# A change to a kernel

A Trainium2 kernel in raw Bass. Each change is traced through the code before it is run; then its result is given, and at the end why.

## The inputs

From the reference program:

~~~python
D_MODEL = 1024
BATCH = 1
SEQ = 512
DEPTH = 1
DEC_BATCH = 8
DEC_SEQ = 1
PAST_LEN = 256
PAGE_SIZE = 128
D_HEAD = 64
A_GROUPS = 3
A_HEADS = 4
A_WINDOWS = (128, 512, 2048)
A_DILATIONS = (1, 4, 16)
B_HEADS = 8
B_LOGIT_OFFSET = -6.0
D_FF = 2816
Q_BLOCK = 128
ALIBI_MAX_EXP = 8.0
RMS_EPS = 1e-6
kernel_name = 'hybrid_dilated_stickbreak_macaron_step'
_drawn_inputs = setup_inputs
def setup_inputs(seed: int = 0) -> dict:
    key = jax.random.key(seed)
    ks = iter(jax.random.split(key, 32))
    f32 = jnp.float32
    def normal(shape, scale):
        return scale * jax.random.normal(next(ks), shape, f32)
    def gain():
        return 1.0 + normal((DEPTH, D_MODEL), 0.05)
    n_pages = PAST_LEN // PAGE_SIZE
    n_used = DEC_BATCH * n_pages
    n_phys = (5 * n_used + 3) // 4
    wa = A_GROUPS * A_HEADS * D_HEAD
    wb = B_HEADS * D_HEAD
    w_in_cols = 3 * wa + 3 * wb + 2 * D_MODEL
    inputs = {}
    inputs['x_prompt'] = normal((BATCH, SEQ, D_MODEL), 1.0)
    inputs['x_sample'] = normal((DEC_BATCH, DEC_SEQ, D_MODEL), 1.0)
    inputs['cache_a1_kv'] = normal((DEPTH, DEC_BATCH, min(A_WINDOWS[0], PAST_LEN), 2, A_HEADS, D_HEAD), 1.0)
    inputs['cache_a2_kv'] = normal((DEPTH, DEC_BATCH, min(A_WINDOWS[1], PAST_LEN), 2, A_HEADS, D_HEAD), 1.0)
    inputs['cache_a3_kv'] = normal((DEPTH, DEC_BATCH, min(A_WINDOWS[2], PAST_LEN), 2, A_HEADS, D_HEAD), 1.0)
    inputs['cache_b_kv'] = normal((DEPTH, n_phys, PAGE_SIZE, 2, B_HEADS, D_HEAD), 1.0)
    perm = jax.random.permutation(next(ks), n_phys)
    inputs['page_table'] = perm[:n_used].reshape(DEC_BATCH, n_pages).astype(jnp.int32)
    inputs['g_ffn1_pre'] = gain()
    inputs['g_ffn1_post'] = gain()
    inputs['w1_gate'] = normal((DEPTH, D_MODEL, D_FF), D_MODEL ** -0.5)
    inputs['w1_up'] = normal((DEPTH, D_MODEL, D_FF), D_MODEL ** -0.5)
    inputs['w1_down'] = normal((DEPTH, D_FF, D_MODEL), D_FF ** -0.5)
    inputs['g_mix_pre'] = gain()
    inputs['g_mix_post'] = gain()
    inputs['w_in'] = normal((DEPTH, D_MODEL, w_in_cols), D_MODEL ** -0.5)
    inputs['b_sb'] = B_LOGIT_OFFSET + normal((DEPTH, B_HEADS), 0.5)
    inputs['p_a'] = normal((DEPTH, A_HEADS * D_HEAD, D_MODEL), (A_HEADS * D_HEAD) ** -0.5)
    inputs['p_b'] = normal((DEPTH, wb, D_MODEL), wb ** -0.5)
    inputs['w_o'] = normal((DEPTH, D_MODEL, D_MODEL), D_MODEL ** -0.5)
    inputs['g_ffn2_pre'] = gain()
    inputs['g_ffn2_post'] = gain()
    inputs['w2_gate'] = normal((DEPTH, D_MODEL, D_FF), D_MODEL ** -0.5)
    inputs['w2_up'] = normal((DEPTH, D_MODEL, D_FF), D_MODEL ** -0.5)
    inputs['w2_down'] = normal((DEPTH, D_FF, D_MODEL), D_FF ** -0.5)
    return inputs
def setup_inputs(seed=0):
    import zlib
    import numpy as np
    out = dict(_drawn_inputs(seed))
    spreads = {}
    factors = {'g_ffn2_post': 3.739}
    for name, (base, spread) in spreads.items():
        noise = np.random.default_rng([zlib.crc32(name.encode()), seed]).standard_normal(out[name].shape)
        drawn = base * np.exp(spread * noise) if base else spread * noise
        out[name] = __import__('jax').numpy.asarray(drawn.astype(out[name].dtype))
    for name, factor in factors.items():
        out[name] = (out[name] * factor).astype(out[name].dtype)
    return out
~~~

## The kernel

This version passes the check below. Parts that the changes do not touch are left out, as marked.

~~~python
from contextlib import ExitStack
import concourse.bass as bass
from concourse import mybir
F32 = mybir.dt.float32
F32R = mybir.dt.float32r
I32 = mybir.dt.int32
ALU = mybir.AluOpType
ACT = mybir.ActivationFunctionType
AX = mybir.AxisListType
P = 128
D = 1024
KD = D // P
SEQ = 512
NB = SEQ // P
DEC = 8
T = SEQ + DEC
G = 2
TG = T // G
FF = 2816
CW = 256
CH = KD * CW
UPS = FF // CW
KF = FF // P
DNS = D // CW
KC = -(-KF // KD)
DH = 64
AG, AH, BH = 3, 4, 8
WA, WB = AG * AH * DH, BH * DH
DIL = (1, 4, 16)
PAST = 256
EPS = 1e-6
SCALE = DH ** -0.5
FAR = 1e30
FFN1, QKV, GA, GB, PA, PB, WO, FFN2 = 0, 34, 49, 53, 57, 58, 60, 64
CHUNKS = 98
R_FFN1, R_QKV, R_GA, R_GB, R_PA, R_PB, R_WO, R_FFN2 = 0, 26, 41, 45, 49, 53, 57, 61
def slope(g, h):
    return 2.0 ** (-8.0 * (g * AH + h + 1) / (AG * AH))
class Placed:
    def __init__(self, nc, at):
        self.nc, self.at = nc, at
    def __call__(self, name, shape, dt=F32):
        n = 4
        for s in shape[1:]:
            n *= s
        t = self.nc.alloc_sbuf_tensor_at(name, shape, dt, offset=self.at)
        self.at += -(-n // 32) * 32
        return t
def step_program(nc, w_stream, x_t, gains_in, b_rows, consts, sample_bias, ka_cache, va_cache1,
# ... lines 50 to 54 left out
    w_hi = perm("w_hi", [P, 2, CH], F32R)
    w_lo = perm("w_lo", [P, 2, CH], F32R)
    raw = perm("raw", [P, 2, CH])
# ... lines 58 to 70 left out
    root = perm("root", [P, G, TG])
    rinv = perm("rinv", [P, G, TG])
    pg = perm("pg", [P, 2 * DEC], I32)
    ident, ones = cst[:, 0:P], cst[:, P:2 * P]
    R = perm.at
# ... lines 76 to 131 left out
    psum = [nc.alloc_psum_tensor(f"bank{i}", [P, 512], F32) for i in range(8)]
    bank = psum[0:4]
    sum_post, sum_pre = psum[4:6], psum[6:8]
    s1, s2, tb, ob = psum[4:8]
    ctx = ExitStack()
    def sem(name):
        return ctx.enter_context(nc.semaphore(name))
    with ctx:
# ... lines 140 to 142 left out
        raw_in = [sem("raw_in0"), sem("raw_in1")]
        hi_made = sem("hi_made")
        lo_made = sem("lo_made")
# ... lines 146 to 152 left out
        post_summed = sem("post_summed")
        h_sq = sem("h_sq")
        h_summed = sem("h_summed")
        root_made = sem("root_made")
        post_rinv = sem("post_rinv")
        f_scaled = sem("f_scaled")
        h_ready = sem("h_ready")
        hn_made = sem("hn_made")
        uh_made = sem("uh_made")
        u_made = sem("u_made")
        mix_in = sem("mix_in")
        mix_ready = sem("mix_ready")
        v_turned = sem("v_turned")
# ... lines 166 to 217 left out
        block = ctx.enter_context(nc.Block())
        def tg(g):
            return slice(g * TG, (g + 1) * TG)
        def out_of(b):
            return bank[b][:, 0:TG]
        def fold_view(src, n):
            return src[:].rearrange("p (t r j c) -> p t r j c", t=n, r=4 // n, c=32)
        def sample_columns(dst, r=None):
            s0 = SEQ if r is None else SEQ + 4 * r
            s1_ = T if r is None else s0 + 4
            return dst[:, 0:2 if r is None else 4, s0:s1_].rearrange("p t (r j) -> p t r j", j=4)
        def wait_chunk_used(eng, n):
            if n < FFN1 + 2 * UPS:
                eng.wait_ge(full[3], R_FFN1 + n - FFN1 + 1)
            elif n < QKV:
                r, kc = divmod(n - 2 * UPS, KC)
                if kc < KC - 1:
                    eng.wait_ge(part_used, (KC - 1) * r + kc + 1)
                else:
                    eng.wait_ge(full[3], R_FFN1 + 2 * UPS + r + 1)
            elif n < PA:
                eng.wait_ge(full[3], R_QKV + n - QKV + 1)
            elif n == PA:
                eng.wait_ge(full[3], R_PA + 4)
            elif n < WO:
                eng.wait_ge(full[3], R_PB + 2 * (n - PB) + 2)
            elif n < FFN2:
                eng.wait_ge(full[3], R_WO + n - WO + 1)
            elif n < FFN2 + 2 * UPS:
                eng.wait_ge(full[3], R_FFN2 + n - FFN2 + 1)
            else:
                r, kc = divmod(n - FFN2 - 2 * UPS, KC)
                if kc < KC - 1:
                    eng.wait_ge(part_used, (KC - 1) * (DNS + r) + kc + 1)
                else:
                    eng.wait_ge(full[3], R_FFN2 + 2 * UPS + r + 1)
        def post_root(p, g):
            return 3 + 4 * p + 2 * g if p < 2 else 11 + g
        def pre_root(q, g):
            return g + 1 if q == 0 else 4 * q + 2 * g
        def out_at(p, r, b):
            if p == 1 and r >= DNS - 2:
                return 16 + 4 * (DNS - 2) + 4 * (b // 2) + 2 * (r - DNS + 2) + b % 2
            return 16 * p + 4 * r + b
        def m2_pieces(u):
            return [3 * (u // 2), 3 * (u // 2) + 1] if u % 2 == 0 else [3 * (u // 2) + 2]
        @block.sync
        def _(sp):
            def load(n, slot, size=CH):
                src = w_stream[n] if isinstance(n, int) else w_stream[bass.ds(n, 1)].rearrange("a p c -> (a p) c")
                sp.dma_start(raw[:, slot, 0:size], src[:, 0:size]).then_inc(raw_in[slot], 16)
            def load_next(n):
                if n >= CHUNKS:
                    return
                sp.wait_ge(lo_made, n - 1)
                start = FFN1 if n < QKV else FFN2
                down = n - start - 2 * UPS
                short = down >= 0 and (n < QKV or n >= FFN2) and down % KC == KC - 1
                load(n, n % 2, (KF - KD * (KC - 1)) * CW if short else CH)
            def ffn_loads(n0):
                with sp.Fori(0, UPS - 1) as i:
                    for s in range(2):
                        sp.wait_ge(lo_made, n0 + 2 * i + 1 + s)
                        load(n0 + 2 * i + 2 + s, s)
                for n in range(n0 + 2 * UPS, n0 + 2 * UPS + DNS * KC):
                    load_next(n)
            for g in range(G):
                for s in range(4):
                    part = (slice(None), slice(2 * s, 2 * s + 2), tg(g))
                    sp.dma_start(h[part], x_t[part]).then_inc(x_in[4 * g + s], 16)
                    if g == 0 and s == 0:
                        sp.dma_start(cst[:], consts[:, 0:2 * P]).then_inc(cst_in, 16)
# ... lines 290 to 313 left out
            def store_v_sample(n, c):
                sp.wait_ge(read[3], R_QKV + c + 1)
                sp.dma_start(vs_t[:, 2 * n:2 * n + 2, :], vt[:, :, SEQ:T]).then_inc(vs_out, 16)
# ... lines 317 to 337 left out
            def page(pool_t, x, slot, sem_in):
                r = sp.value_load(pg[0:1, x:x + 1], min_val=0, max_val=kb_pool.shape[0] - 1)
                sp.dma_start(slot[:], pool_t[bass.ds(r, 1)].rearrange("a p c -> (a p) c")).then_inc(sem_in, 16)
            def load_keys_a(x):
                if x >= 4:
                    sp.wait_ge(ring_used, x - 3)
                sp.dma_start(ring[x % 4][:, 0:422], ka_cache[x]).then_inc(ring_in[x % 4], 16)
            def load_key_pages(y0, y1):
                for y in range(y0, y1):
                    if y >= 8:
                        sp.wait_ge(ring_used, y - 3)
                    page(kb_pool, y, ring[y % 4] if y >= 8 else blocks[4 + y], (ring_in[y % 4] if y >= 8 else page_in[y]))
            def load_value_pages(y0, y1):
                for y in range(y0, y1):
                    if y < 4:
                        sp.wait_ge(ring_used, 13 + y)
                    elif y == 4:
                        sp.wait_ge(va_used, 1)
                    elif y >= 12:
                        sp.wait_ge(ring_used, 17 + y - 12)
                    page(vb_pool, y, blocks[y % 12], page_in[y - 4] if 4 <= y < 12 else ring_in[y % 4])
# ... lines 359 to 388 left out
            for g in range(G):
                for s in range(4):
                    part = (slice(None), slice(2 * s, 2 * s + 2), tg(g))
                    sp.wait_ge(h_ready, 16 + 4 * g + s + 1)
                    sp.dma_start(y_t[part], h[part]).then_inc(stored, 16)
            sp.wait_ge(stored, 8 * 16)
            sp.wait_ge(ka_out, 48)
# ... lines 396 to 400 left out
        def _(pool):
            def lo(n, slot):
                pool.wait_ge(hi_made, n + 1)
                pool.tensor_tensor(w_lo[:, slot, :], raw[:, slot, :], w_hi[:, slot, :].bitcast(F32),
                                   ALU.subtract).then_inc(lo_made, 1)
            def los(n0, n1):
                for n in range(n0, n1):
                    lo(n, n % 2)
            def scale_f(p, g):
                pool.wait_ge(post_rinv, 2 * p + g + 1)
                for s in range(2, 4):
                    part = f[:, 2 * s:2 * s + 2, tg(g)]
                    pool.tensor_tensor(part, part, rinv[:, g:g + 1, :].to_broadcast([P, 2, TG]),
                                       ALU.mult).then_inc(f_scaled, 1)
            def boundary(p, n):
                scale_f(p, 0)
                if n < CHUNKS:
                    lo(n, 0)
                    lo(n + 1, 1)
                scale_f(p, 1)
            with pool.Fori(0, QKV // 2) as i:
                lo(2 * i, 0)
                lo(2 * i + 1, 1)
            boundary(0, QKV)
            pool.wait_ge(full[3], R_QKV)
            pool.memset(qz_a[:], 0.0).then_inc(pool_own, 1)
            pool.memset(qz_b[:], 0.0).then_inc(pool_own, 1)
            los(QKV + 2, QKV + 5)
            los(QKV + 5, QKV + 8)
            pool.wait_ge(read[3], R_QKV + 6)
            pool.tensor_copy(k_self[:], k_a[:, :, SEQ:T]).then_inc(pool_own, 1)
            los(QKV + 8, QKV + 13)
            los(QKV + 13, GB + 1)
            pool.wait_ge(pool_own, 3)
            for b in range(DEC):
                if b == 4:
                    lo(GB + 1, 0)
                pool.wait_ge(ring_in[b % 4], 16 * (b // 4 + 1))
                for g, col in enumerate((128, 193, 210)):
                    dst = ring[b % 4][:, 0:422].rearrange("p (t k) -> p t k", t=2)
                    pool.tensor_copy(dst[:, :, col], k_self[:, 2 * g:2 * g + 2, b]).then_inc(self_in, 1)
            los(GB + 2, FFN2)
            boundary(1, FFN2)
            with pool.Fori(0, (CHUNKS - FFN2 - 2) // 2) as i:
                lo(2 * i + FFN2 + 2, 0)
                lo(2 * i + FFN2 + 3, 1)
            boundary(2, CHUNKS)
        @block.scalar
        def _(act):
            def hi_copy(slot):
                act.activation(w_hi[:, slot, :], raw[:, slot, :], ACT.Copy).then_inc(hi_made, 1)
            def hi(n):
                if n >= CHUNKS:
                    return
                act.wait_ge(raw_in[n % 2], 16 * (n // 2 + 1))
                if n >= 2:
                    wait_chunk_used(act, n - 2)
                hi_copy(n % 2)
            def square_h(q, g):
                for t in range(KD):
                    c = 16 * q + 8 * g + t
                    if q == 0:
                        act.wait_ge(x_in[4 * g + t // 2], 16)
                    else:
                        act.wait_ge(h_ready, 8 * (q - 1) + 4 * g + t // 2 + 1)
                    if c >= 4:
                        act.wait_ge(h_summed, c - 3)
                    act.activation(sqh[t % 4], h[:, t, tg(g)], ACT.Square).then_inc(h_sq, 1)
            def warm_sqrt():
                act.activation(warm[:], eps[:], ACT.Sqrt)
            def take_root(src, summed, count, g):
                act.wait_ge(summed, count)
                act.activation(root[:, g, :], src[g][:, 0:TG], ACT.Sqrt, bias=eps[:, 0:1],
                               scale=1.0 / D).then_inc(root_made, 1)
            def u_top(q, g):
                for t in range(KD):
                    if t % 2 == 0:
                        act.wait_ge(hn_made, 8 * q + 4 * g + t // 2 + 1)
                    act.activation(u_hi[:, t, tg(g)], f[:, t, tg(g)], ACT.Copy,
                                   scale=gain[:, 2 * q, t:t + 1]).then_inc(uh_made, 1)
            def square_out(p, r0, r, b):
                act.wait_ge(full[b], r0 + r + 1)
                if r:
                    act.wait_ge(acc_added, out_at(p, r - 1, b) + 1)
                elif p:
                    act.wait_ge(acc_added, out_at(p - 1, DNS - 1, b) + 1)
                act.activation(sqa[:, b, :], out_of(b), ACT.Square).then_inc(post_sq, 1)
            def next_group(q, read_out):
                read_out(0)
                read_out(1)
                warm_sqrt()
                square_h(q, 1)
                take_root(sum_pre, h_summed, 16 * q + 16, 1)
                u_top(q, 1)
                read_out(2)
                read_out(3)
            def boundary(p, r0, n, read_out):
                for r in range(DNS - 2 if p == 1 else DNS - 1, DNS):
                    for b in range(2):
                        square_out(p, r0, r, b)
                take_root(sum_post, post_summed, 2 * p + 1, 0)
                if p == 1:
                    square_out(p, r0, DNS - 2, 2)
                    square_out(p, r0, DNS - 2, 3)
                hi(n)
                if p < 2:
                    square_h(p + 1, 0)
                square_out(p, r0, DNS - 1, 2)
                if p < 2:
                    take_root(sum_pre, h_summed, 16 * (p + 1) + 8, 0)
                square_out(p, r0, DNS - 1, 3)
                hi(n + 1)
                if p < 2:
                    u_top(p + 1, 0)
                take_root(sum_post, post_summed, 2 * p + 2, 1)
                if p < 2:
                    next_group(p + 1, read_out)
            def silu_out(b, r):
                act.wait_ge(full[b], r)
                act.activation(sg[:, b, :], out_of(b), ACT.Silu).then_inc(read[b], 1)
            def ffn_up(n0, r0):
                hi(n0 + 2)
                hi(n0 + 3)
                with act.Fori(1, UPS) as i:
                    for b in range(4):
                        silu_out(b, r0 + 1 + 2 * i)
                    for s in range(2):
                        act.wait_ge(raw_in[s], n0 * 8 + 32 + 16 * i)
                        act.wait_ge(full[3], r0 + 1 + s + 2 * i)
                        hi_copy(s)
            def outputs(p, r0, n0, kc, read_out):
                for r in range(DNS - 2 if p == 1 else DNS - 1):
                    n = n0 + kc * r
                    for j in range(kc - 1):
                        hi(n + j + 2)
                    for b in range(4):
                        square_out(p, r0, r, b)
                    hi(n + kc + 1)
                    if r == 0:
                        warm_sqrt()
                if p != 1:
                    hi(n0 + kc * DNS - 1)
                boundary(p, r0, n0 + kc * DNS, read_out)
            def project_out(c, b):
                g, t = divmod(b, 2)
                act.wait_ge(full[b], R_QKV + c + 1)
                kind, j = (c // 3, c % 3) if c < 9 else ((c - 9) // 2, (c - 9) % 2)
                if kind == 2:
                    v = c - 6 if c < 9 else c - 10
                    if b == 0 and v:
                        act.wait_ge(v_turned, 3 * v if v < 4 else 11)
                        act.wait_ge(vs_out, 16 * v)
                    dst, scale = vt[:, t, tg(g)], 1.0
                else:
                    dst = ((q_a, k_a) if c < 9 else (q_b, k_b))[kind][:, 2 * j + t, tg(g)]
                    scale = SCALE if kind == 0 else 1.0
                act.activation(dst, out_of(b), ACT.Copy, scale=scale).then_inc(read[b], 1)
            act.wait_ge(consts_ready, 1)
            warm_sqrt()
            square_h(0, 0)
            hi(0)
            take_root(sum_pre, h_summed, 8, 0)
            act.wait_ge(consts_ready, 3)
            u_top(0, 0)
            hi(1)
            next_group(0, lambda b: silu_out(b, R_FFN1 + 1))
            ffn_up(FFN1, R_FFN1)
            outputs(0, R_FFN1 + 2 * UPS, FFN1 + 2 * UPS, KC, lambda b: project_out(0, b))
            def spread_q(dst, src, tiles, r):
                act.wait_ge(read[3], r)
                for half in range(2):
                    rows = slice(64 * half, 64 * half + 64)
                    for i in range(tiles):
                        hd = 2 * (i % 2 if tiles == 6 else i) + half
                        act.activation(dst[rows, i, :, hd], src[rows, i, SEQ:T], ACT.Copy).then_inc(qz_made, 1)
            for c in range(9):
                for b in range(4 if c else 0):
                    project_out(c, b)
                if c == 3:
                    act.wait_ge(pool_own, 2)
                    spread_q(qz_a, q_a, 6, R_QKV + 3)
                hi(QKV + c + 2)
            def a_where(u):
                r, hd = divmod(u, AH)
                return r, hd // 2, 64 * (hd % 2)
            def a_expo(u):
                act.wait_ge(a_max, u + 1)
                act.activation(sc[:, u % 2, :], sc[:, u % 2, :], ACT.Exp, bias=stat[:, 2 + u % 2:3 + u % 2],
                               accum_out=stat[:, 4 + u % 2:5 + u % 2]).then_inc(a_exp, 1)
            def a_top(u):
                r, t, po = a_where(u)
                act.wait_ge(a_out, u + 1)
                act.activation(oa_hi[po:po + 64, t, r:SEQ:4], ob[po:po + 64, 0:P], ACT.Copy).then_inc(a_hi, 1)
            a_expo(0)
            for u in range(16):
# ... lines 596 to 602 left out
                if u >= 2:
                    act.wait_ge(a_out, u - 1)
                act.activation(p_t[:, u % 2, 0:512], tb[:], ACT.Copy).then_inc(a_pt_act, 1)
                for j in m2_pieces(u):
                    if j % 4 == 3:
# ... lines 608 to 612 left out
            def b_sigmoid(w):
                hd, i = divmod(w, NB)
                act.wait_ge(b_scored, w + 1)
                if w >= 2:
                    act.wait_ge(b_turned, w - 1)
                n = (i + 1) * P
                act.activation(beta[:, w % 2, 0:n], (s1, s2)[w % 2][:, 0:n], ACT.Sigmoid,
                               bias=bias_b[:, hd:hd + 1]).then_inc(b_beta, 1)
            def b_top(w):
                hd, i = divmod(w, NB)
                po = 64 * (hd % 2)
                act.wait_ge(b_out, w + 1)
                act.activation(ob_hi[po:po + 64, hd // 2, i * P:(i + 1) * P], ob[po:po + 64, 0:P],
                               ACT.Copy).then_inc(b_hi, 1)
            def gate_out(dst, r0, j):
                c, b = divmod(j, 4)
                act.wait_ge(full[b], r0 + c + 1)
                act.activation(dst[:, 2 * c + b % 2, tg(b // 2)], out_of(b), ACT.Sigmoid).then_inc(read[b], 1)
# ... lines 631 to 651 left out
            def fold_copy(x, src):
                act.activation(folded[x], src[:], ACT.Copy).then_inc(fold_copied, 1)
            def fold_top(x, src, dst, n):
                act.wait_ge(fold_turned, x + 1)
                for half in range(2):
                    rows = slice(64 * half, 64 * half + 64)
                    act.activation(dst[rows], fold_view(src, n)[rows, :, :, :, half], ACT.Copy).then_inc(s_hi, 1)
            for j in range(16):
# ... lines 660 to 665 left out
                if j == 7:
                    act.wait_ge(s_turned, 1)
                    turned = tb[:].rearrange("p (r n c) -> p r n c", r=2, n=2)
                    dst = pt_a.rearrange("p (r n) c -> p r n c", r=2)
                    act.activation(dst[:, :, 0, :], turned[:, :, 0, :], ACT.Copy).then_inc(s_pt, 1)
                    act.activation(dst[0:83, :, 1, :], turned[0:83, :, 1, :], ACT.Copy).then_inc(s_pt, 1)
                if j == 8:
                    act.wait_ge(ring_used, 16)
                    act.activation(s_beta.rearrange("p r k -> p (r k)"), s2[:], ACT.Sigmoid,
                                   bias=bias_b[:, BH:BH + 1]).then_inc(s_sig, 1)
                if j == 11:
                    act.wait_ge(s_turned, 2)
                    act.activation(pt_b.rearrange("p n c -> p (n c)"), ob[:], ACT.Copy).then_inc(s_pt, 1)
                    act.wait_ge(s_prob, 3)
                    fold_copy(0, s1)
# ... lines 681 to 692 left out
            def m_round(x):
                act.wait_ge(m_sum, x + 1)
                r, b = divmod(x, 4)
                act.activation(m_hi[:, 2 * r + b % 2, tg(b // 2)], m_tmp[x % 4], ACT.Copy).then_inc(m_top, 1)
            for x in range(16):
                m_round(x)
# ... lines 699 to 704 left out
        def _(dve):
            def drain():
                dve.drain()
            def u_scale(q, g):
                dve.wait_ge(root_made, pre_root(q, g))
                drain()
                dve.reciprocal(rinv[:, g, :], root[:, g, :])
                drain()
                r = rinv[:, g:g + 1, :].to_broadcast([P, 2, TG])
                for s in range(4):
                    part = slice(2 * s, 2 * s + 2)
                    dve.tensor_tensor(f[:, part, tg(g)], h[:, part, tg(g)], r, ALU.mult).then_inc(hn_made, 1)
            def u_low(q, g):
                drain()
                for t in range(KD):
                    dve.wait_ge(uh_made, 16 * q + 8 * g + t + 1)
                    dve.scalar_tensor_tensor(u_lo[:, t, tg(g)], f[:, t, tg(g)], gain[:, 2 * q, t:t + 1],
                                             u_hi[:, t, tg(g)].bitcast(F32), ALU.mult,
                                             ALU.subtract).then_inc(u_made, 1)
            def h_of(p, g):
                dve.wait_ge(root_made, post_root(p, g))
                drain()
                dve.reciprocal(rinv[:, g, :], root[:, g, :]).then_inc(post_rinv, 1)
                drain()
                for s in range(2):
                    part = f[:, 2 * s:2 * s + 2, tg(g)]
                    dve.tensor_tensor(part, part, rinv[:, g:g + 1, :].to_broadcast([P, 2, TG]), ALU.mult)
                drain()
                for s in range(4):
                    if s >= 2:
                        dve.wait_ge(f_scaled, 2 * (2 * p + g) + s - 1)
                    part = h[:, 2 * s:2 * s + 2, tg(g)]
                    dve.tensor_tensor(part, part, f[:, 2 * s:2 * s + 2, tg(g)], ALU.add).then_inc(h_ready, 1)
            def take_out(p, r, b):
                g, t = divmod(b, 2)
                dve.wait_ge(post_sq, out_at(p, r, b) + 1)
                dve.tensor_scalar(f[:, 2 * r + t, tg(g)], out_of(b), gain[:, 2 * p + 1, 2 * r + t:2 * r + t + 1],
                                  None, ALU.mult).then_inc(read[b], 1)
                if r == 0 and t == 0:
                    dve.tensor_copy(acc[:, g, :], sqa[:, b, :]).then_inc(acc_added, 1)
                else:
                    dve.tensor_tensor(acc[:, g, :], acc[:, g, :], sqa[:, b, :], ALU.add).then_inc(acc_added, 1)
                drain()
            def outputs(p):
                last = DNS - 2 if p == 1 else DNS - 1
                for r in range(last):
                    for b in range(4):
                        take_out(p, r, b)
                for r in range(last, DNS):
                    take_out(p, r, 0)
                    take_out(p, r, 1)
                h_of(p, 0)
                for r in range(last, DNS - 1):
                    take_out(p, r, 2)
                    take_out(p, r, 3)
                take_out(p, DNS - 1, 2)
                if p < 2:
                    u_scale(p + 1, 0)
                take_out(p, DNS - 1, 3)
                if p < 2:
                    u_low(p + 1, 0)
                h_of(p, 1)
                if p < 2:
                    u_scale(p + 1, 1)
                    u_low(p + 1, 1)
            def ffn_up(r0):
                with dve.Fori(0, UPS) as i:
                    for b in range(4):
                        g, t = divmod(b, 2)
                        dve.wait_ge(full[b], r0 + 2 + 2 * i)
                        x = tmp[:, b % 2, :]
                        dve.tensor_tensor(x, sg[:, b, :], out_of(b), ALU.mult).then_inc(read[b], 1)
                        drain()
                        top = hid_hi[:, bass.ds(2 * i + t, 1), tg(g)].rearrange("p a c -> p (a c)")
                        dve.tensor_copy(top, x)
                        drain()
                        low = hid_lo[:, bass.ds(2 * i + t, 1), tg(g)].rearrange("p a c -> p (a c)")
                        dve.tensor_tensor(low, x, top.bitcast(F32), ALU.subtract).then_inc(hid_made, 1)
            dve.memset(eps[:], EPS).then_inc(consts_ready, 1)
            dve.wait_ge(const_in, 48)
            for site in (1, 5):
                dve.tensor_scalar(gain[:, site, :], gain[:, site, :], 0.5, None, ALU.mult).then_inc(consts_ready, 1)
            for g in range(G):
                u_scale(0, g)
# ... lines 789 to 819 left out
            def a_norm(u):
                dve.wait_ge(a_exp, u + 1)
                dve.reciprocal(stat[:, 6 + u % 2:7 + u % 2], stat[:, 4 + u % 2:5 + u % 2])
                drain()
                dve.tensor_scalar(sc[:, u % 2, :], sc[:, u % 2, :], stat[:, 6 + u % 2:7 + u % 2], None,
                                  ALU.mult).then_inc(a_prob, 1)
            def a_low(u):
                r, hd = divmod(u, AH)
                t, po = hd // 2, 64 * (hd % 2)
                dve.wait_ge(a_hi, u + 1)
                dve.tensor_tensor(oa_lo[po:po + 64, t, r:SEQ:4], ob[po:po + 64, 0:P],
                                  oa_hi[po:po + 64, t, r:SEQ:4].bitcast(F32), ALU.subtract).then_inc(a_lo, 1)
# ... lines 832 to 861 left out
            def b_low(w):
                hd, i = divmod(w, NB)
                po = 64 * (hd % 2)
                dve.wait_ge(b_hi, w + 1)
                dst = slice(i * P, (i + 1) * P)
                dve.tensor_tensor(ob_lo[po:po + 64, hd // 2, dst], ob[po:po + 64, 0:P],
                                  ob_hi[po:po + 64, hd // 2, dst].bitcast(F32), ALU.subtract).then_inc(b_lo, 1)
# ... lines 869 to 905 left out
            def fold_low(k, src, hi_t, lo_t, n, r=None):
                for half in range(2):
                    rows = slice(64 * half, 64 * half + 64)
                    dve.wait_ge(s_hi, k + half + 1)
                    dve.tensor_tensor(sample_columns(lo_t, r)[rows], fold_view(src, n)[rows, :, :, :, half],
                                      sample_columns(hi_t, r)[rows].bitcast(F32), ALU.subtract).then_inc(s_lo, 1)
            fold_low(0, tb, oa_hi, oa_lo, 2)
            for r in range(2):
                fold_low(2 + 2 * r, (s1, s2)[r], ob_hi, ob_lo, 4, r)
            for x in range(16):
# ... lines 916 to 918 left out
                dve.wait_ge(full[b], R_PA + r + 1)
                dve.tensor_tensor(part, part, out_of(b), ALU.mult).then_inc(read[b], 1)
            drain()
            def m_low(x):
                r, b = divmod(x, 4)
                where = (slice(None), 2 * r + b % 2, tg(b // 2))
                dve.wait_ge(m_top, x + 1)
                dve.tensor_tensor(m_lo[where], m_tmp[x % 4], m_hi[where].bitcast(F32),
                                  ALU.subtract).then_inc(m_made, 1)
            for x in range(16):
                r, b = divmod(x, 4)
                where = (slice(None), 2 * r + b % 2, tg(b // 2))
                dve.wait_ge(full[b], R_PB + r + 1)
                dve.tensor_tensor(m_tmp[x % 4], gate_b[where], out_of(b), ALU.mult).then_inc(read[b], 1)
                drain()
                dve.tensor_tensor(m_tmp[x % 4], m_tmp[x % 4], gate_a[where], ALU.add).then_inc(m_sum, 1)
# ... lines 935 to 941 left out
        def _(pe):
            def product(b, slot, kw, k, cols, x_hi, x_lo, kx, first, last):
                g = b // 2
                w = w_hi[:, slot, :].rearrange("p (k c) -> p k c", k=kw)[:, k, cols]
                v = w_lo[:, slot, :].rearrange("p (k c) -> p k c", k=kw)[:, k, cols]
                hi_x, lo_x = x_hi[:, kx, tg(g)], x_lo[:, kx, tg(g)]
                pe.matmul(out_of(b), w, hi_x, start=first, stop=False)
                pe.matmul(out_of(b), w, lo_x, start=False, stop=False)
                return pe.matmul(out_of(b), v, hi_x, start=False, stop=last)
            def tile_cols(b):
                t = b % 2
                return slice(t * P, (t + 1) * P)
            def u_item(slot, b, r, q=None, part=None):
                if part != 1:
                    pe.wait_ge(read[b], r)
                for k in {None: range(KD), 0: range(KD // 2), 1: range(KD // 2, KD)}[part]:
                    if q is not None and b % 2 == 0:
                        pe.wait_ge(u_made, 16 * q + 8 * (b // 2) + k + 1)
                    mm = product(b, slot, KD, k, tile_cols(b), u_hi, u_lo, k, k == 0, k == KD - 1)
                if part != 0:
                    mm.then_inc(full[b], 1)
            def sum_h(q, g):
                for t in range(KD):
                    pe.wait_ge(h_sq, 16 * q + 8 * g + t + 1)
                    pe.matmul(sum_pre[g][:, 0:TG], ones, sqh[t % 4], start=t == 0,
                              stop=t == KD - 1).then_inc(h_summed, 1)
            def sum_out(p, g):
                pe.wait_ge(acc_added, out_at(p, DNS - 1, 2 * g + 1) + 1)
                pe.matmul(sum_post[g][:, 0:TG], ones, acc[:, g, :], start=True, stop=True).then_inc(post_summed, 1)
            def first_chunks(q, n, r):
                pe.wait_ge(lo_made, n + 1)
                u_item(n % 2, 0, r, q)
                if q:
                    sum_out(q - 1, 1)
                u_item(n % 2, 1, r, q)
                pe.wait_ge(lo_made, n + 2)
                u_item((n + 1) % 2, 0, r + 1)
                sum_h(q, 1)
                u_item((n + 1) % 2, 1, r + 1)
                for c in range(2):
                    for b in (2, 3):
                        u_item((n + c) % 2, b, r + c, None if c else q)
            def ffn_up(q, n0, r0):
                first_chunks(q, n0, r0)
                with pe.Fori(1, UPS) as i:
                    for s in range(2):
                        pe.wait_ge(lo_made, n0 + 1 + s + 2 * i)
                        for b in range(4):
                            u_item(s, b, r0 + s + 2 * i)
            def down_item(slot, b, r, kc, sums=None):
                if kc == 0:
                    pe.wait_ge(read[b], r)
                ks = min(KD, KF - KD * kc)
                for k in range(ks):
                    if k == ks // 2 and sums is not None:
                        sum_out(sums, 0)
                    mm = product(b, slot, KD, k, tile_cols(b), hid_hi, hid_lo, KD * kc + k,
                                 kc == 0 and k == 0, kc == KC - 1 and k == ks - 1)
                if kc == KC - 1:
                    mm.then_inc(full[b], 1)
                elif b == 3:
                    mm.then_inc(part_used, 1)
            def down_waits(p, n, kc):
                pe.wait_ge(lo_made, n + 1)
                made = 4 * UPS * (0 if p == 0 else 1)
                pe.wait_ge(hid_made, made + min(2 * KD * (kc + 1), 4 * UPS))
            def ffn_down(p, n0, r0):
                def chunk(slot, n, r, kc):
                    down_waits(p, n, kc)
                    for b in range(4):
                        down_item(slot, b, r, kc)
                with pe.Fori(0, DNS // 2 - 1) as i:
                    for j in range(2 * KC):
                        chunk(j % 2, n0 + j + 2 * KC * i, r0 + j // KC + 2 * i, j % KC)
                n1, r1 = n0 + 2 * KC * (DNS // 2 - 1), r0 + DNS - 2
                for j in range(2 * KC - 2):
                    chunk(j % 2, n1 + j, r1 + j // KC, j % KC)
                for j in (2 * KC - 2, 2 * KC - 1):
                    down_waits(p, n1 + j, j % KC)
                    for b in (0, 1):
                        down_item(j % 2, b, r1 + 1, j % KC)
                down_item(0, 2, r1 + 1, KC - 2, sums=p)
                down_item(0, 3, r1 + 1, KC - 2)
                down_item(1, 2, r1 + 1, KC - 1)
                if p < 2:
                    sum_h(p + 1, 0)
                down_item(1, 3, r1 + 1, KC - 1)
            pe.wait_ge(cst_in, 16)
            sum_h(0, 0)
            ffn_up(0, FFN1, R_FFN1)
            ffn_down(0, FFN1 + 2 * UPS, R_FFN1 + 2 * UPS)
            def turn_v(n):
                r = R_QKV + (6 + n if n < 3 else 10 + n)
                pe.wait_ge(read[3], r + 1)
                for t in range(2):
                    if n == 4:
                        pe.wait_ge((a_pt_act, a_lo)[t], 16)
                    elif n == 3:
                        pe.wait_ge((a_pt_act, a_lo)[t], 13 - t)
                    elif n:
                        pe.wait_ge(v_placed, 3 * n)
                    for blk in range(NB):
                        src = vt[:, t, blk:SEQ:4] if n in (1, 2) else vt[:, t, blk * P:(blk + 1) * P]
                        mm = pe.transpose((tb, ob)[t][:, blk * P:(blk + 1) * P], src, ident)
                    mm.then_inc(v_turned, 1)
            def turn_v_samples(n):
                pe.wait_ge(v_placed, 3 * n + 1)
                for t in range(2):
                    mm = pe.transpose(tb[0:DEC, t * P:(t + 1) * P], vt[:, t, SEQ:T], ident)
                mm.then_inc(v_turned, 1)
            first_chunks(1, QKV, R_QKV)
            for c in range(2, 9):
                pe.wait_ge(lo_made, QKV + c + 1)
                for b in range(4):
                    u_item((QKV + c) % 2, b, R_QKV + c)
# ... lines 1057 to 1071 left out
            def a_turn(u):
                pe.wait_ge(a_prob, u + 1)
                pe.wait_ge(a_pt_act, u)
                pe.wait_ge(v_placed, 9 + 2 * (u >= 13))
                pe.wait_ge(a_biased, 3 * min(u + 2, 16))
                for n in range(6):
                    dst = tb[:, n * P:(n + 1) * P] if n < 4 else s2[:, (n - 2) * P:(n - 1) * P]
                    mm = pe.transpose(dst, sc[:, u % 2, n * P:(n + 1) * P], ident)
                mm.then_inc(a_turned, 1)
# ... lines 1081 to 1110 left out
            def gate_item(j, part=None):
                if j % 4 == 0 and part != 1:
                    pe.wait_ge(lo_made, GA + j // 4 + 1)
                u_item((GA + j // 4) % 2, j % 4, R_GA + j // 4, part=part)
# ... lines 1115 to 1126 left out
            def b_turn(w):
                pe.wait_ge(b_weight, w + 1)
                pe.wait_ge(b_wt, w)
                for n in range(w % NB + 1):
                    mm = pe.transpose(tb[:, n * P:(n + 1) * P], beta[:, w % 2, n * P:(n + 1) * P], ident)
                mm.then_inc(b_turned, 1)
            def b_apply(w):
                hd, i = divmod(w, NB)
                po = 64 * (hd % 2)
                pe.wait_ge(b_wt, w + 1)
                pe.wait_ge(b_lo, w)
                for n in range(i + 1):
                    mm = pe.matmul(ob[po:po + 64, 0:P], v_b[:, n, hd * DH:(hd + 1) * DH],
                                   w_t[:, w % 2, n * P:(n + 1) * P], start=n == 0, stop=n == i)
                mm.then_inc(b_out, 1)
# ... lines 1142 to 1154 left out
            def sample_keys_a(x):
                pe.wait_ge(ring_in[x % 4], 16 * (x // 4 + 1))
                pe.wait_ge(self_in, 3 * (x + 1))
                slot, row, rnd = ring[x % 4], 32 * (x % 4), x // 4
                for g, (k0, k1) in enumerate(((0, 129), (129, 194), (194, 211))):
                    for t in range(2):
                        mm = pe.matmul(s1[row:row + AH, rnd * 211 + k0:rnd * 211 + k1], qz_a[:, 2 * g + t, x, :],
                                       slot[:, t * 211 + k0:t * 211 + k1], start=t == 0, stop=t == 1)
                mm.then_inc(ring_used, 1)
            def sample_keys_b(y):
                pe.wait_ge(ring_in[y % 4] if y >= 8 else page_in[y], 16 * (y // 4 + 1) if y >= 8 else 16)
                slot = ring[y % 4] if y >= 8 else blocks[4 + y]
                b, pgi = divmod(y, 2)
                row, col = 32 * (b % 4), (b // 4) * 256 + pgi * P
                for t in range(4):
                    mm = pe.matmul(s2[row:row + BH, col:col + P], qz_b[:, t, b, :], slot[:, t * P:(t + 1) * P],
                                   start=t == 0, stop=t == 3)
                mm.then_inc(ring_used if y >= 8 else page_used, 1)
            def sample_turn_a():
                pe.wait_ge(s_prob, 2)
                pe.wait_ge(b_wt, 32)
                for r in range(2):
                    pe.transpose(tb[:, 2 * r * P:(2 * r + 1) * P], s_a[:, r, 0:P], ident)
                    mm = pe.transpose(tb[0:83, (2 * r + 1) * P:(2 * r + 2) * P], s_a[:, r, P:211], ident)
                mm.then_inc(s_turned, 1)
            def sample_turn_b():
                pe.wait_ge(s_prob, 3)
                pe.wait_ge(b_lo, 32)
                for n in range(4):
                    r, pgi = divmod(n, 2)
                    mm = pe.transpose(ob[:, n * P:(n + 1) * P], s_beta[:, r, pgi * P:(pgi + 1) * P], ident)
                mm.then_inc(s_turned, 1)
# ... lines 1187 to 1215 left out
            def fold_turn(x, dst):
                pe.wait_ge(fold_copied, x + 1)
                for n in range(4):
                    mm = pe.transpose(dst[:, n * P:(n + 1) * P], folded[x][:, n * P:(n + 1) * P], ident)
                mm.then_inc(fold_turned, 1)
# ... lines 1221 to 1272 left out
            def wo_item(r, b, sums=False):
                pe.wait_ge(read[b], R_WO + r)
                for k in range(KD):
                    if k == KD // 2 and sums:
                        sum_out(1, 0)
                    mm = product(b, (WO + r) % 2, KD, k, tile_cols(b), m_hi, m_lo, k, k == 0, k == KD - 1)
                mm.then_inc(full[b], 1)
# ... lines 1280 to 1291 left out
def _chunk(w, rows, cols):
    import numpy as np
    k = (rows.stop - rows.start) // P
    c = w[rows, cols].reshape(k, P, cols.stop - cols.start).transpose(1, 0, 2).reshape(P, -1)
    if c.shape[1] < CH:
        c = np.concatenate([c, np.zeros((P, CH - c.shape[1]), c.dtype)], axis=1)
    return c
# ... lines 1299 to 1301 left out
    def ffn(wg, wu, wd):
        for j in range(UPS):
            for w in (wg, wu):
                yield _chunk(w, every, slice(j * CW, (j + 1) * CW))
        for j in range(DNS):
            for kc in range(KC):
                yield _chunk(wd, slice(kc * D, min((kc + 1) * D, FF)), slice(j * CW, (j + 1) * CW))
# ... lines 1309 to 1333 left out
def kernel(x_prompt, x_sample, cache_a1_kv, cache_a2_kv, cache_a3_kv, cache_b_kv, page_table,
# ... lines 1335 to 1354 left out
    arrays = {
# ... lines 1356 to 1359 left out
        "b_rows": np.concatenate([np.tile(b_rows, (P, 1)), np.tile(b_rows, P // BH)[:, None]], axis=1),
# ... lines 1361 to 1375 left out
    args = [nc.dram_tensor(k, a.shape, mybir.dt.from_np(a.dtype), kind="ExternalInput").ap() for k, a in arrays.items()]
    args += [nc.dram_tensor(k, s, F32, kind="ExternalOutput").ap() for k, s in outs.items()]
# ... lines 1378 to 1380 left out
    def rows_of(t):
        return t.transpose(2, 1, 0).reshape(t.shape[2], -1)
# ... lines 1383 to 1398 left out
~~~

## The check

Each version is built for the chip and then run in the instruction-level simulator with its race detector on. The run must end, and the outputs must be finite and agree with the reference within bounds. A version can fail by a data race, a semaphore race, a deadlock, NaN or inf, wrong values, a read of memory that it has not written, or a refusal by the build. The simulator fills memory that was never written with NaN and refuses most reads of bytes that still belong to an earlier tile. The race detector takes semaphore waits and drains, with what follows from them, as order. Queue order serves between TensorE's matmuls and transposes, except in the row-tile case below; on another engine it does not order a compute instruction's write after an earlier compute instruction's read, whatever the distance. It also counts as data races, when nothing orders them, two engines on one PSUM bank and 32-partition quadrant, reads included; two matmuls from different row tiles of one tiling mode into one bank and quadrant; and two Pool instructions in which different Q7 cores both read or both write the same 16 partitions, the cores being counted from each operand's start partition. A wait on an engine's compute instruction covers its earlier compute instructions. Most reads of SBUF or PSUM bytes last written under another tensor's name are refused, padding included.

## Change 1, to the kernel above

~~~diff
--- before.py
+++ after.py
@@ -156,6 +156,9 @@
         root_made = sem("root_made")
         post_rinv = sem("post_rinv")
         f_scaled = sem("f_scaled")
+        pre_rinv = sem("pre_rinv")
+        hn_pool = sem("hn_pool")
+        hi_half = sem("hi_half")
         h_ready = sem("h_ready")
         hn_made = sem("hn_made")
         uh_made = sem("uh_made")
@@ -255,6 +258,8 @@
             return 3 + 4 * p + 2 * g if p < 2 else 11 + g
         def pre_root(q, g):
             return g + 1 if q == 0 else 4 * q + 2 * g
+        def hn_at(q, g):
+            return 2 + 2 * (2 * q + g) if q or g else 0
         def out_at(p, r, b):
             if p == 1 and r >= DNS - 2:
                 return 16 + 4 * (DNS - 2) + 4 * (b // 2) + 2 * (r - DNS + 2) + b % 2
@@ -412,20 +417,45 @@
                     part = f[:, 2 * s:2 * s + 2, tg(g)]
                     pool.tensor_tensor(part, part, rinv[:, g:g + 1, :].to_broadcast([P, 2, TG]),
                                        ALU.mult).then_inc(f_scaled, 1)
+            def scale_h(q, g):
+                pool.wait_ge(pre_rinv, 2 * q + g)
+                for s in range(2, 4):
+                    part = (slice(None), slice(2 * s, 2 * s + 2), tg(g))
+                    pool.tensor_tensor(f[part], h[part], rinv[:, g:g + 1, :].to_broadcast([P, 2, TG]),
+                                       ALU.mult).then_inc(hn_pool, 1)
             def boundary(p, n):
                 scale_f(p, 0)
                 if n < CHUNKS:
                     lo(n, 0)
+                    scale_h(p + 1, 0)
                     lo(n + 1, 1)
                 scale_f(p, 1)
-            with pool.Fori(0, QKV // 2) as i:
+                if n < CHUNKS:
+                    scale_h(p + 1, 1)
+                    lo_by_halves(n + 2, p + 2)
+                    lo(n + 3, 1)
+            def lo_by_halves(n, count):
+                pool.wait_ge(hi_half, count)
+                half = CH // 2
+                pool.tensor_tensor(w_lo[:, 0, 0:half], raw[:, 0, 0:half], w_hi[:, 0, 0:half].bitcast(F32),
+                                   ALU.subtract)
+                pool.wait_ge(hi_made, n + 1)
+                pool.tensor_tensor(w_lo[:, 0, half:CH], raw[:, 0, half:CH], w_hi[:, 0, half:CH].bitcast(F32),
+                                   ALU.subtract).then_inc(lo_made, 1)
+            lo(0, 0)
+            lo(1, 1)
+            scale_h(0, 1)
+            lo_by_halves(2, 1)
+            lo(3, 1)
+            with pool.Fori(2, QKV // 2) as i:
                 lo(2 * i, 0)
                 lo(2 * i + 1, 1)
+            boundary(0, QKV)
             boundary(0, QKV)
             pool.wait_ge(full[3], R_QKV)
             pool.memset(qz_a[:], 0.0).then_inc(pool_own, 1)
             pool.memset(qz_b[:], 0.0).then_inc(pool_own, 1)
-            los(QKV + 2, QKV + 5)
+            los(QKV + 4, QKV + 5)
             los(QKV + 5, QKV + 8)
             pool.wait_ge(read[3], R_QKV + 6)
             pool.tensor_copy(k_self[:], k_a[:, :, SEQ:T]).then_inc(pool_own, 1)
@@ -441,9 +471,9 @@
                     pool.tensor_copy(dst[:, :, col], k_self[:, 2 * g:2 * g + 2, b]).then_inc(self_in, 1)
             los(GB + 2, FFN2)
             boundary(1, FFN2)
-            with pool.Fori(0, (CHUNKS - FFN2 - 2) // 2) as i:
-                lo(2 * i + FFN2 + 2, 0)
-                lo(2 * i + FFN2 + 3, 1)
+            with pool.Fori(0, (CHUNKS - FFN2 - 4) // 2) as i:
+                lo(2 * i + FFN2 + 4, 0)
+                lo(2 * i + FFN2 + 5, 1)
             boundary(2, CHUNKS)
         @block.scalar
         def _(act):
@@ -456,6 +486,12 @@
                 if n >= 2:
                     wait_chunk_used(act, n - 2)
                 hi_copy(n % 2)
+            def hi_by_halves(n):
+                act.wait_ge(raw_in[0], 16 * (n // 2 + 1))
+                wait_chunk_used(act, n - 2)
+                half = CH // 2
+                act.activation(w_hi[:, 0, 0:half], raw[:, 0, 0:half], ACT.Copy).then_inc(hi_half, 1)
+                act.activation(w_hi[:, 0, half:CH], raw[:, 0, half:CH], ACT.Copy).then_inc(hi_made, 1)
             def square_h(q, g):
                 for t in range(KD):
                     c = 16 * q + 8 * g + t
@@ -475,7 +511,10 @@
             def u_top(q, g):
                 for t in range(KD):
                     if t % 2 == 0:
-                        act.wait_ge(hn_made, 8 * q + 4 * g + t // 2 + 1)
+                        if t < 4 or (q, g) == (0, 0):
+                            act.wait_ge(hn_made, hn_at(q, g) + t // 2 + 1)
+                        else:
+                            act.wait_ge(hn_pool, 2 * (2 * q + g - 1) + t // 2 - 1)
                     act.activation(u_hi[:, t, tg(g)], f[:, t, tg(g)], ACT.Copy,
                                    scale=gain[:, 2 * q, t:t + 1]).then_inc(uh_made, 1)
             def square_out(p, r0, r, b):
@@ -519,7 +558,7 @@
                 act.wait_ge(full[b], r)
                 act.activation(sg[:, b, :], out_of(b), ACT.Silu).then_inc(read[b], 1)
             def ffn_up(n0, r0):
-                hi(n0 + 2)
+                hi_by_halves(n0 + 2)
                 hi(n0 + 3)
                 with act.Fori(1, UPS) as i:
                     for b in range(4):
@@ -560,10 +599,14 @@
             square_h(0, 0)
             hi(0)
             take_root(sum_pre, h_summed, 8, 0)
+            square_h(0, 1)
             act.wait_ge(consts_ready, 3)
             u_top(0, 0)
+            take_root(sum_pre, h_summed, 16, 1)
             hi(1)
-            next_group(0, lambda b: silu_out(b, R_FFN1 + 1))
+            u_top(0, 1)
+            for b in range(4):
+                silu_out(b, R_FFN1 + 1)
             ffn_up(FFN1, R_FFN1)
             outputs(0, R_FFN1 + 2 * UPS, FFN1 + 2 * UPS, KC, lambda b: project_out(0, b))
             def spread_q(dst, src, tiles, r):
@@ -579,7 +622,7 @@
                 if c == 3:
                     act.wait_ge(pool_own, 2)
                     spread_q(qz_a, q_a, 6, R_QKV + 3)
-                hi(QKV + c + 2)
+                (hi if c else hi_by_halves)(QKV + c + 2)
             def a_where(u):
                 r, hd = divmod(u, AH)
                 return r, hd // 2, 64 * (hd % 2)
@@ -708,15 +751,17 @@
             def u_scale(q, g):
                 dve.wait_ge(root_made, pre_root(q, g))
                 drain()
-                dve.reciprocal(rinv[:, g, :], root[:, g, :])
+                recip = dve.reciprocal(rinv[:, g, :], root[:, g, :])
+                if q or g:
+                    recip.then_inc(pre_rinv, 1)
                 drain()
-                r = rinv[:, g:g + 1, :].to_broadcast([P, 2, TG])
-                for s in range(4):
-                    part = slice(2 * s, 2 * s + 2)
-                    dve.tensor_tensor(f[:, part, tg(g)], h[:, part, tg(g)], r, ALU.mult).then_inc(hn_made, 1)
-            def u_low(q, g):
+                for s in range(2 if q or g else 4):
+                    part = (slice(None), slice(2 * s, 2 * s + 2), tg(g))
+                    dve.tensor_tensor(f[part], h[part], rinv[:, g:g + 1, :].to_broadcast([P, 2, TG]),
+                                      ALU.mult).then_inc(hn_made, 1)
                 drain()
-                for t in range(KD):
+            def u_low(q, g, tiles=range(KD)):
+                for t in tiles:
                     dve.wait_ge(uh_made, 16 * q + 8 * g + t + 1)
                     dve.scalar_tensor_tensor(u_lo[:, t, tg(g)], f[:, t, tg(g)], gain[:, 2 * q, t:t + 1],
                                              u_hi[:, t, tg(g)].bitcast(F32), ALU.mult,
@@ -760,9 +805,11 @@
                 take_out(p, DNS - 1, 2)
                 if p < 2:
                     u_scale(p + 1, 0)
+                if p < 2:
+                    u_low(p + 1, 0, range(KD // 2))
                 take_out(p, DNS - 1, 3)
                 if p < 2:
-                    u_low(p + 1, 0)
+                    u_low(p + 1, 0, range(KD // 2, KD))
                 h_of(p, 1)
                 if p < 2:
                     u_scale(p + 1, 1)
@@ -951,12 +998,14 @@
             def tile_cols(b):
                 t = b % 2
                 return slice(t * P, (t + 1) * P)
-            def u_item(slot, b, r, q=None, part=None):
+            def u_item(slot, b, r, q=None, part=None, sums=None):
                 if part != 1:
                     pe.wait_ge(read[b], r)
                 for k in {None: range(KD), 0: range(KD // 2), 1: range(KD // 2, KD)}[part]:
                     if q is not None and b % 2 == 0:
                         pe.wait_ge(u_made, 16 * q + 8 * (b // 2) + k + 1)
+                    if sums is not None and k == KD - 2:
+                        sum_out(sums, 1)
                     mm = product(b, slot, KD, k, tile_cols(b), u_hi, u_lo, k, k == 0, k == KD - 1)
                 if part != 0:
                     mm.then_inc(full[b], 1)
@@ -970,9 +1019,7 @@
                 pe.matmul(sum_post[g][:, 0:TG], ones, acc[:, g, :], start=True, stop=True).then_inc(post_summed, 1)
             def first_chunks(q, n, r):
                 pe.wait_ge(lo_made, n + 1)
-                u_item(n % 2, 0, r, q)
-                if q:
-                    sum_out(q - 1, 1)
+                u_item(n % 2, 0, r, q, sums=q - 1)
                 u_item(n % 2, 1, r, q)
                 pe.wait_ge(lo_made, n + 2)
                 u_item((n + 1) % 2, 0, r + 1)
@@ -982,7 +1029,13 @@
                     for b in (2, 3):
                         u_item((n + c) % 2, b, r + c, None if c else q)
             def ffn_up(q, n0, r0):
-                first_chunks(q, n0, r0)
+                if q:
+                    first_chunks(q, n0, r0)
+                else:
+                    for c in range(2):
+                        pe.wait_ge(lo_made, n0 + c + 1)
+                        for b in range(4):
+                            u_item(c, b, r0 + c, None if c else q)
                 with pe.Fori(1, UPS) as i:
                     for s in range(2):
                         pe.wait_ge(lo_made, n0 + 1 + s + 2 * i)
@@ -1028,6 +1081,7 @@
                 down_item(1, 3, r1 + 1, KC - 1)
             pe.wait_ge(cst_in, 16)
             sum_h(0, 0)
+            sum_h(0, 1)
             ffn_up(0, FFN1, R_FFN1)
             ffn_down(0, FFN1 + 2 * UPS, R_FFN1 + 2 * UPS)
             def turn_v(n):
~~~

### Trace

1. The diff, hunk by hunk.
 - Three semaphores are added: `pre_rinv`, `hn_pool`, `hi_half`. `hn_at(q, g)` is a new base for `hn_made`.
 - Pool gains `scale_h` (f tiles 4–7 from h and rinv) and `lo_by_halves` (slot 0 of w_lo). `boundary` grows, chunks 0–3 are peeled, the Fori starts at 2, a second `boundary(0, QKV)` line is added, and `los(QKV + 4, QKV + 5)` replaces `los(QKV + 2, QKV + 5)`.
 - Pool's FFN2 loop starts at FFN2+4.
 - ACT gains `hi_by_halves`, new waits in `u_top`, and a reordered start.
 - DVE: `u_scale` makes two parts instead of four, the drain moves from `u_low` to `u_scale`, and `u_low` comes in halves.
 - PE: `sum_out` moves inside `u_item` at k = 6, the q = 0 start no longer uses `first_chunks`, and `sum_h(0, 1)` moves up.

2. Counts of the new semaphores. `pre_rinv` is incremented unless q = g = 0, so (0,1) gives 1, (1,0) 2, (1,1) 3, (2,0) 4. `scale_h` waits for `2 * q + g`: 1, 2, 3, 4. `hn_made` gives 4 for (0,0) and 2 for each later pair; `hn_at(0,1)` = 4, `hn_at(1,0)` = 6, `hn_at(1,1)` = 8. `hn_pool` for (1,0), t = 4: 2·1+2−1 = 3, after the two of (0,1). These agree when each `scale_h` runs once.

3. The start: can it hang? ACT runs squares of group 0, hi(0), root 0, squares of group 1, `u_top(0,0)`, root 1, hi(1), `u_top(0,1)`. PE issues `sum_h(0,0)` and `sum_h(0,1)` before any product, so neither root waits on a product. Pool runs lo(0), lo(1), then `scale_h(0,1)` on `pre_rinv` ≥ 1, which DVE makes after root 1. hi(1) comes before `u_top(0,1)`, so lo(1) does not stand behind that. The DVE calls after `u_scale(0, g)` are partly left out. No cycle shows in the printed lines.

4. Halves of chunk 2. ACT waits `wait_chunk_used(act, 0)`, full[3] ≥ 1, before writing w_hi[0]. Pool waits `hi_half` ≥ 1, then `hi_made` ≥ 3, before each half. The w_lo write thus follows PE's reads of chunk 0 through ACT's wait. `lo_made` rises once, after both halves, which is what the next load into slot 0 waits for.

5. The moved drain. Does `u_low` read f before it is written? The first half is covered by the drain that ends `u_scale`. The second half reads tiles that Pool writes: ACT waits `hn_pool`, then increments `uh_made`, and DVE waits on that. Ordered.

6. `sum_out` at k = 6 for q = 1. PE has waited for `u_made` of tile 6, then for `acc_added` from the last `take_out(0, 3, 3)`. DVE issues that between the halves of `u_low`, needing only ACT's square, which precedes `u_top`. No cycle. For q = 0 `first_chunks` is not called, so `sums=-1` never arises.

7. Pool around QKV = 34. The Fori from 2 to 16 covers chunks 4–33, so `lo_made` = 34. The first `boundary(0, 34)` issues `scale_f(0,0)`, lo(34), `scale_h(1,0)`, lo(35), `scale_f(0,1)`, `scale_h(1,1)`, `lo_by_halves(36, 2)` and lo(37). `lo_made` reaches 38, which fits `los(QKV + 4, ...)`. Then the same call stands again. Is it a diff artefact? One line is context and one is added, and no `boundary` line is removed, so both execute.

8. The second call's waits. `scale_f(0,0)` waits `post_rinv` ≥ 1, already 2. It multiplies f tiles 4–7 of group 0 in place again. The readers of those tiles are behind: Pool passed `hi_made` ≥ 38, hi(37) waited for chunk 35's full[3], and PE waited for `u_made` before that. This step alone damages no printed live value, unless left-out placements reuse f.

9. The second lo(34, 0): `pool.wait_ge(hi_made, n + 1)` asks for 35, long met. It writes all of w_lo[:, 0, :], reading raw[:, 0, :] and w_hi[:, 0, :]. Slot 0 now belongs to chunk 36, whose `lo_made` = 37 released PE: `pe.wait_ge(lo_made, QKV + c + 1)` with c = 2 is 37. PE then reads w_lo[0] in its 32 products with `v`.
 What orders those reads before Pool's write? Pool's strongest wait is `hi_made` ≥ 38, from hi(37), and that waited for `full[3]` ≥ R_QKV + 2, the use of chunk 35. Chunk 36 gives R_QKV + 3, on which nothing before this write waits. Pool's write and PE's reads are unordered: a data race in SBUF.

10. A second race in the same instruction. `load_next(38)`, if it is what the left-out SP lines call there, waits `lo_made` ≥ 37 and writes raw[0] by DMA, while Pool reads raw[0] with no wait on `raw_in`. hi(38) writes w_hi[0] after full[3] = R_QKV + 3 and the load, also unordered with Pool's read. The first race does not need the left-out lines.

11. Further on, the counts are shifted. The second call adds four to `lo_made`, so 42 stands when only chunks up to 37 have been made. PE would start chunks 38–41 without their low parts, and loads would overwrite raw too early. `f_scaled` reaches 8, so `h_of(1, g)`, which waits for 5 to 8, passes before Pool scales f: another data race. `hn_pool` is four ahead as well, so `u_top(2, 0)` reads f too early. `hi_half` only has waits of 2, already met, so the repeat does not block.

12. Does anything stop the run before step 9? The repeated waits are all satisfied, so Pool does not hang, and the new operands are SBUF tensors within their own shapes, as Pool requires. The added `scale_h` writes f after `pre_rinv`, which follows DVE's reads in `h_of`. No earlier fault was found.

13. Weighing: the duplicated `boundary(0, QKV)` is certain on every schedule. Its lo(34, 0) rewrites w_lo slot 0 with no order against PE's reads of chunk 36. Wrong values and run-ahead counts would follow, but the unordered access is met first. The forecast is a data race.

Verdict before the run: it fails with a data race (chance of passing: 2 in 100).

### Result

The version failed with a data race.

~~~text
RaceCondition: Single-core race (core 0)
WRITE(f_54) without proper synchronization with prior op READ(u_lo_55) which is PE instruction #3408, but this WRITE is only synchronized with PE instructions through #3394.
Prior Instruction I-5525 :  PE Matmult out=[dt.float32@bank0_set:[[512, 128], [1, 260]]] in=[dt.float32r@u_lo_55_set+2080:[[4160, 128], [1, 260]], dt.float32r@w_hi_50_set+1024:[[4096, 128], [1, 128]]] start_tensor_calc=False stop_tensor_calc=False tile_size=(128, 128) tile_position=(0, 0) 
Current Instruction I-901 :  PL TensorTensor wait:S[post_rinv]>=1 out=[dt.float32@f_54_set+2080:[[4160, 128], [520, 2], [1, 260]]] in=[dt.float32@f_54_set+2080:[[4160, 128], [520, 2], [1, 260]], dt.float32@rinv_67_set:[[520, 128], [0, 2], [1, 260]]] op=AluOpType.mult  update:S[f_scaled]++1
~~~

## Trying a fix

Steps 7 and 13 name the repeated `boundary(0, QKV)`. Its `scale_f(0, 0)` is I-901; the message shows `f` and `u_lo` overlapping, step 8's exception. #3394 ends chunk 35; #3408, fourteen matmuls later, is chunk 36's k = 4 product with `lo_x`. One call must go.

~~~diff
--- before.py
+++ after.py
@@ -451,5 +451,4 @@
                 lo(2 * i, 0)
                 lo(2 * i + 1, 1)
-            boundary(0, QKV)
             boundary(0, QKV)
             pool.wait_ge(full[3], R_QKV)
~~~

With one call, `f_scaled`, `hn_pool` and `lo_made` match their waits again: chunks 34 to 37 are made once and `los(QKV + 4, QKV + 5)` continues at 38. The other boundaries and the FFN2 loop from 68 to 97 count correctly. Pool no longer rescales `u_lo` under PE. The remaining risk is a hidden fault in the reordered start or in left-out lines; the printed chains of waits show none. Chance of passing: 90 in 100.

The patched version passed the check.

The patched version passed the check, so one `boundary(0, QKV)` is enough and the rest of the change runs clean there; it was not run on a chip. The patch cures the fault and gives up no part of the change: `scale_h`, the halves and the moved `sum_out` all stay. No hunk was tested alone. The readings and numbers of the try hold, and the code shows no other place to mend.

## Why change 1 failed

The deciding rule comes from the message and the check: a write needs semaphore order after an earlier read on another engine. Before the change the single call's `f_scaled` counts were what `h_of` awaited before that round's `u_lo` existed. A chip would be harmed by the repeat: the Trainium skill's architecture page says engines synchronise only through semaphores, and live `u_lo` data would be rescaled.

The trace in hindsight. Step 7 decided it by seeing that both calls execute. The cause is right, but the pair reported is another one than step 9's.

Step 8 is false: "The readers of those tiles are behind"; chunk 36 still reads those bytes as `u_lo`. Its caveat about left-out placements was the open doubt, now settled.

Step 12, "No earlier fault was found", and step 13, "the unordered access is met first", fail with it: `scale_f(0, 0)` precedes lo(34, 0).

Step 11, "`hi_half` only has waits of 2", holds for the repeat; elsewhere 1 and 3 are awaited.

The lo(34, 0) race of step 9 and the counts of step 11 follow from the code but were not run to; the patched version lacks both. The `raw[0]` part of step 10 rested on left-out SP lines; the write of `w_hi[0]` by hi(38) is in the printed ACT code.

To carry over. When an edit leaves a call standing twice, test whether each wait in the repeat is already met, and set every in-place write against later readers of the same bytes, including tensors whose placement is not visible.
